# A change to a kernel

A Trainium2 kernel in raw Bass. Each change is traced through the code before it is run; then its result is given, and at the end why.

## The inputs

From the reference program:

~~~python
D_MODEL = 1024
BATCH = 1
SEQ = 256
DEPTH = 2
HEAD_DIM = 64
HEADS_A = 8
HEADS_B = 8
HEADS_C = 8
WIDTH = HEADS_A * HEAD_DIM
N_BRANCH = 3
ROPE_DIM = HEAD_DIM // 4
ROPE_THETA = 500000.0
MOBA_BLOCK = 256
MOBA_TOPK = 3
MOBA_Q_CHUNK = 32
IDX_HEADS = 8
IDX_DIM = 64
DSA_TOPK_MAX = 256
Q_BLOCK = 128
RMS_EPS = 1e-6
SECTION_SIZES = (
    WIDTH, WIDTH, WIDTH, WIDTH,
    WIDTH, WIDTH, WIDTH, WIDTH,
    WIDTH, WIDTH, WIDTH, WIDTH,
    IDX_HEADS * IDX_DIM, IDX_DIM, IDX_HEADS,
    HEADS_C,
    N_BRANCH * D_MODEL,
)
D_IN = sum(SECTION_SIZES)
SPLIT_POINTS = tuple(int(v) for v in np.cumsum(SECTION_SIZES)[:-1])
GRID_W = 64
CTX_LEN = 256
N_FOURIER_GROUPS = 4
FOURIER_GROUP_DIM = D_MODEL // 8
FOURIER_WIDTH = N_FOURIER_GROUPS * FOURIER_GROUP_DIM
N_SGU_HEADS = 4
SGU_HEAD_DIM = D_MODEL // 8
SGU_WIDTH = N_SGU_HEADS * SGU_HEAD_DIM
CHUNK = 128
EVEN_IN_WIDTH = FOURIER_WIDTH + 2 * SGU_WIDTH
EVEN_OUT_WIDTH = FOURIER_WIDTH + SGU_WIDTH
NA_HEADS = 16
def setup_inputs(seed=0):
    out = dict(first_inputs(seed))
    for name, value in second_inputs(seed + 1).items():
        if name != "x":
            out[name + "_2"] = value
    return out
def setup_inputs(seed=0):
    import zlib
    import numpy as np
    out = dict(_drawn_inputs(seed))
    spreads = {}
    factors = {'norm_gain': 3.842,
     'even_b_s_2': 3.418,
     'odd_q_g_2': 8.0,
     'odd_k_g_2': 8.0,
     'odd_rpb_2': 38.052,
     'ffn_conv_b_2': 8.0}
    for name, (base, spread) in spreads.items():
        noise = np.random.default_rng([zlib.crc32(name.encode()), seed]).standard_normal(out[name].shape)
        drawn = base * np.exp(spread * noise) if base else spread * noise
        out[name] = __import__('jax').numpy.asarray(drawn.astype(out[name].dtype))
    for name, factor in factors.items():
        out[name] = (out[name] * factor).astype(out[name].dtype)
    return out
~~~

## The kernel

This version passes the check below. Parts that the changes do not touch are left out, as marked.

~~~python
from contextlib import ExitStack
import numpy as np
import concourse.bass as bass
from concourse import mybir
F32 = mybir.dt.float32
F32R = mybir.dt.float32r
ALU = mybir.AluOpType
ACT = mybir.ActivationFunctionType
AX = mybir.AxisListType
P = 128
D = 1024
KC = D // P
SEQ = 256
CTX = 256
DEPTH = 2
# ... lines 16 to 18 left out
K_IDX0 = Q_IDX0 + 512
W_IDX0 = K_IDX0 + HD
MERGE0 = W_IDX0 + 16
D_FF = 2816
FC = D_FF // P
# ... lines 24 to 29 left out
DMA_SCRATCH = 16 * 1024
SBUF_BYTES = 224 * 1024
SLOTS = 4
UNIT = 2048
BANKS = 3
# ... lines 35 to 37 left out
AHEAD = 2
ROWS = {}
# ... lines 40 to 42 left out
    ROWS[_name] = _n
    _n += _count
VROWS = 384
# ... lines 46 to 85 left out
class Steps:
# ... lines 87 to 90 left out
        self.part = "start"
        self.layer = 0
    def step(self, *names):
        self.count[self.part] += 1
        for name in names:
            self.names[(self.part, name)] = self.count[self.part]
        return 1
# ... lines 98 to 108 left out
    def latest(self, *names):
        if self.part == "end":
            return max(self.at(x.lstrip("<"), before=x[0] == "<") for x in names)
        n = [self.known.get(("layer", x.lstrip("<")), 0) - (self.total("layer") if x[0] == "<" else 0) for x in names]
        return self.layer * self.total("layer") + (self.total("layer") + self.total("start") + max(n))
    def at(self, name, before=False):
        if before and self.part == "layer":
            return self.layer * self.total("layer") + (self.total("start") + self.known.get(("layer", name), 0))
        for part in (self.part, "layer", "start"):
            if (part, name) in self.known and not (before and part == "end"):
                return self.value(part, self.known[(part, name)])
        assert not self.known, name
        return 1
    def last(self):
        return self.value(self.part, self.count[self.part])
# ... lines 124 to 133 stand in the diff
    units += [("out", i) for i in range(4)]
    return units
BATCHES = [(x, qt, hg) for x in "iabc" for qt in range(2) for hg in range(2)]
def layer_order():
    order, ada = [], [0]
    def ada_unit(n=1):
        for _ in range(n):
            order.append(("ada", ada[0]))
# ... lines 142 to 154 stand in the diff
                order.append(("turn", k - 1, 1))
            if k < len(BATCHES):
                order.append(("scores", k))
        if n >= 5 and n % 2 == 1:
            if 4 <= k - 1 < len(BATCHES):
                order.append(("values", k - 1))
# ... lines 161 to 167 stand in the diff
            order.append(("csum",))
        if n in (3, 5):
# ... lines 170 to 175 stand in the diff
            order.append(("topk", 1, n - 11))
# ... lines 177 to 182 stand in the diff
    return order
ORDER = layer_order()
UNITS = [(kind, i) for what, *rest in ORDER if what == "unit" for kind, i in [rest]]
assert len(UNITS) % SLOTS == 0
JOBS = {}
# ... lines 188 to 196 left out
    order = [("final norm",), ("ctx",)]
# ... lines 198 to 243 left out
    for kind in ("nk", "nv"):
# ... lines 245 to 263 left out
    return 1 if kind in ("nq", "wo", "up1", "down0", "down1") else 2
END_JOBS = {}
# ... lines 266 to 270 left out
    if kind in ("f", "u", "vs", "nq", "nk", "nv"):
# ... lines 272 to 277 left out
def program(nc, ins, out, known):
    with ExitStack() as ctx:
        at = [DMA_SCRATCH]
        def sb(name, shape, dt=F32, offset=None):
            size = 4 * int(np.prod(shape[1:]))
            if offset is None:
                offset = at[0]
                at[0] += (size + 31) // 32 * 32
            return nc.alloc_sbuf_tensor_at(name, shape, dt, offset=offset)
        def bank(name, shape):
            return ctx.enter_context(nc.psum_tensor(name, shape, F32))
        def sem(name):
            return ctx.enter_context(nc.semaphore(name))
        raw = sb("raw", [P, SLOTS, UNIT])
        w_hi = sb("w_hi", [P, SLOTS, UNIT], F32R)
        w_lo = sb("w_lo", [P, SLOTS, UNIT], F32R, offset=DMA_SCRATCH)
        ada_raw = sb("ada_raw", [P, UNIT])
        ident = sb("ident", [P, P])
        ones = sb("ones", [P, P])
        vec = sb("vec", [P, VROWS])
# ... lines 298 to 300 left out
        x_t = sb("x_t", [P, KC, SEQ])
# ... lines 302 to 308 stand in the diff
        v = [sb(f"v{s}", [P, 2, WIDTH]) for s in range(2)]
# ... lines 310 to 314 left out
        turned = sb("turned", [P, 4, SEQ])
        scaled = sb("scaled", [P, 4, SEQ])
# ... lines 317 to 320 left out
        rope = sb("rope", [P, 2, SEQ])
# ... lines 322 to 328 left out
        w_small = sb("w_small", [P, KC, 80])
        w_small_lo = sb("w_small_lo", [P, KC, 80], F32R, offset=small_at)
        w_small_hi = sb("w_small_hi", [P, KC, 80], F32R)
        o_gated = sb("o_gated", [P, 2, 2, P])
# ... lines 333 to 338 stand in the diff
        add_parts = sb("add_parts", [P, 2])
        token_rstd1 = sb("token_rstd1", [P, 2])
        fbias = sb("fbias", [P, DEPTH, 8])
        fbias_now = sb("fbias_now", [P, 8])
        w_f = sb("w_f", [P, 2, 16])
# ... lines 344 to 353 left out
        at[0] = base
# ... lines 355 to 408 left out
        vec_in = qk[0][:, 0:2, :].rearrange("p a b -> p (a b)")[:, 0:VROWS].rearrange("p (a b) -> p a b", a=3)
# ... lines 410 to 412 left out
        bank_s = bank("bank_s", [P, 4, SEQ])
        bank_t = bank("bank_t", [P, 4, P])
        bank_o = bank("bank_o", [P, 512])
        bank_m = bank("bank_m", [P, 512])
        pe_steps, act_steps, dve_steps, pool_steps = (sem(f"{n}_steps") for n in ("pe", "act", "dve", "pool"))
        raw_loaded = [sem(f"raw_loaded{s}") for s in range(SLOTS)]
        ada_loaded = sem("ada_loaded")
        x_loaded = sem("x_loaded")
        consts_loaded = sem("consts_loaded")
        small_loaded = sem("small_loaded")
        stored = sem("stored")
        ctx_loaded = sem("ctx_loaded")
# ... lines 425 to 430 stand in the diff
        def enter(part, layer=0):
            for s in every:
                s.part, s.layer = part, layer
        def loaded(u, layer):
            return layer * (16 * len(UNITS) // SLOTS) + 16 * (u // SLOTS + 1)
# ... lines 436 to 438 left out
        for u, (kind, i) in enumerate(END_UNITS):
# ... lines 440 to 457 left out
        CONSTS = 6
        @block.sync
        def _(sp):
# ... lines 461 to 464 left out
            with sp.Fori(0, DEPTH) as layer:
                enter("layer", layer)
# ... lines 467 to 474 stand in the diff
                    sp.sem_inc(sp_passed, 1)
                    slot = raw[:, u % SLOTS, :]
# ... lines 477 to 481 left out
                    else:
# ... lines 483 to 488 left out
                        elif kind == "qi":
                            src = columns(Q_IDX0 + i * 256, 256)
                        else:
# ... lines 492 to 497 stand in the diff
                        sp.sem_inc(sp_passed, 1)
                        sp.dma_start(ada_raw[:, :].rearrange("p (c n) -> p c n", c=KC),
# ... lines 500 to 533 left out
        def _(pe):
# ... lines 535 to 540 stand in the diff
                        dst = [bank_s[:, 0:2, :], bank_s[:, 2:4, :], bank_o[:, :].rearrange("p (j t) -> p j t", j=2),
# ... lines 542 to 562 stand in the diff
                bank_m_read = []
                for what, *arg in ORDER:
# ... lines 565 to 575 stand in the diff
                        if kind == "out" and i == 0:
                            need.append("merged lo1")
                        for j in range(2 if kind == "branch" else 1):
# ... lines 579 to 584 left out
                            else:
                                pe.wait_ge(act_steps, act_.at(f"empty{b3}", before=k < BANKS))
# ... lines 587 to 603 stand in the diff
                                        for n, (w, a) in enumerate(((wl, ah), (wh, al), (wh, ah))):
                                            last = nc.tensor.matmul(ov[:, m, :], w[:, c, m0:m0 + P], a[:, a0 + c, :],
                                                                    start=c == 0 and n == 0,
                                                                    stop=c == kcs - 1 and n == 2)
                            last.then_inc(pe_steps, pe_.step(f"job{k}", f"unit{u}"))
# ... lines 609 to 614 stand in the diff
                        b3 = (k - BANKS) % len(JOBS)
# ... lines 616 to 626 left out
                    elif what == "ada turn":
# ... lines 628 to 661 stand in the diff
                        for t in range(2):
                            last = nc.tensor.matmul(bank_o[:, t * 16:t * 16 + 16], small_rows[:, t * P:t * P + P],
# ... lines 664 to 740 left out
            for what, *arg in END:
                if what == "unit":
# ... lines 743 to 748 left out
# ... lines 749 to 755 stand in the diff
                        a_ready = [f"h2 lo{tag} {c}" for c in range(KC)]
                    if kind == "eo":
                        ah, al = f_hi, f_lo
# ... lines 759 to 967 left out
        def _(act):
            enter("start")
            act.sem_inc(act_steps, act_.total("layer") or 1)
# ... lines 971 to 973 left out
            act.dma_start(pick[:, :], ins["pick"]).then_inc(consts_loaded, 16)
            act.dma_start(add_parts[:, :], ins["add_parts"]).then_inc(consts_loaded, 16)
# ... lines 976 to 996 stand in the diff
            act.wait_ge(dve_steps, dve_.at("s"))
            for s in range(2):
                nc.scalar.activation(s_cols[:, :, s], s_f[:, s, :], ACT.Copy, scale=0.5
                                     ).then_inc(act_steps, act_.step("s cols"))
# ... lines 1001 to 1016 stand in the diff
                            if kind == "qi":
                                dst = qk[1][:, 2 * i:2 * i + 2, :]
# ... lines 1019 to 1037 left out
                            act.wait_ge(pe_steps, pe_.at(f"job{k}"))
# ... lines 1039 to 1044 stand in the diff
                    elif what == "ada":
# ... lines 1046 to 1048 left out
                        nc.scalar.activation(ada_row[:, i % 2, :], bank_g[k % BANKS][:, 0:256], ACT.Copy
                                             ).then_inc(act_steps, act_.step(f"empty{k}", f"ada row{i}"))
                    elif what == "squares":
# ... lines 1052 to 1072 stand in the diff
                        nc.scalar.activation(small_rows, bank_m[0:80, 0:SEQ], ACT.Copy
                                             ).then_inc(act_steps, act_.step("small rows"))
# ... lines 1075 to 1129 left out
            def high(u):
                n = size(END_UNITS[u][0])
                act.wait_ge(raw_loaded[u % SLOTS], end_value[u])
                act.wait_ge(pe_steps, pe_.at(f"unit{len(UNITS) - SLOTS + u if u < SLOTS else u - SLOTS}",
                                             before=u < SLOTS))
                nc.scalar.activation(w_hi[:, u % SLOTS, 0:n], raw[:, u % SLOTS, 0:n], ACT.Copy
                                     ).then_inc(act_steps, act_.step(f"hi{u}"))
# ... lines 1137 to 1160 left out
            for what, *arg in END:
# ... lines 1162 to 1224 left out
                elif what == "squares":
# ... lines 1226 to 1235 left out
                    for s_ in range(norm_tiles(tag) // 2):
                        nc.scalar.activation(h2[:, c, s_ * SEQ:s_ * SEQ + SEQ], x_streams[s_][:, c, :], ACT.Square
                                             ).then_inc(act_steps, act_.step(f"squares{tag} {c}"))
# ... lines 1239 to 1254 stand in the diff
                            act.wait_ge(dve_steps, dve_.at(f"normed{tag} 1"))
# ... lines 1256 to 1354 left out
        def _(pool):
            enter("start")
            pool.sem_inc(pool_steps, pool_.total("layer") or 1)
            nc.gpsimd.memset(eps[:, :], EPS).then_inc(pool_steps, pool_.step("eps"))
            nc.gpsimd.memset(ones[:, :], 1.0).then_inc(pool_steps, pool_.step("ones"))
            nc.gpsimd.memset(logf[:, :, :], 0.0).then_inc(pool_steps, pool_.step("logf"))
            nc.gpsimd.memset(s_cols[:, :, :], 0.0).then_inc(pool_steps, pool_.step("s cols"))
# ... lines 1362 to 1368 stand in the diff
                    x, = arg
                    src = ki[:, :].rearrange("p (o t) -> p o t", o=1) if x == "ki" else (
# ... lines 1371 to 1373 left out
                    if x == "ki":
# ... lines 1375 to 1382 stand in the diff
            for what, *arg in END:
# ... lines 1384 to 1402 left out
        def _(dve):
            enter("start")
            dve.sem_inc(dve_steps, dve_.total("layer") or 1)
            own = lambda: dve.wait_ge(dve_steps, dve_.last())
# ... lines 1407 to 1414 stand in the diff
            add_squares(3)
# ... lines 1416 to 1421 left out
            with dve.Fori(0, DEPTH) as layer:
                enter("layer", layer)
                def low(u):
                    dve.wait_ge(act_steps, act_.at(f"hi{u}"))
                    nc.vector.tensor_tensor(w_lo[:, u % SLOTS, :], raw[:, u % SLOTS, :],
                                            w_hi[:, u % SLOTS, :].bitcast(F32), ALU.subtract
                                            ).then_inc(dve_steps, dve_.step(f"lo{u}"))
# ... lines 1429 to 1434 stand in the diff
                                      ).then_inc(dve_steps, dve_.step("fbias"))
# ... lines 1436 to 1446 left out
                for what, *arg in ORDER:
                    if what == "unit":
                        kind, i = arg
                        if pending is not None:
                            normalize(pending)
# ... lines 1452 to 1457 stand in the diff
                                continue
                            gb = bank_g[k % BANKS][:, :].rearrange("p (m t) -> p m t", m=2)
# ... lines 1460 to 1483 left out
# ... lines 1484 to 1518 stand in the diff
# ... lines 1519 to 1529 left out
                    elif what == "rope":
# ... lines 1531 to 1541 left out
                        nc.vector.stream_shuffle(turned[:, 0:n, :], buf, [(m + 8) % 16 if m < 16 else m for m in range(32)]
# ... lines 1543 to 1549 stand in the diff
                        nc.vector.tensor_tensor(buf, turned[:, 0:n, :], scaled[:, 0:n, :], ALU.add
                                                ).then_inc(dve_steps, dve_.step("rope " + x))
# ... lines 1552 to 1648 left out
            def low(u):
                n = size(END_UNITS[u][0])
                dve.wait_ge(act_steps, act_.at(f"hi{u}"))
                nc.vector.tensor_tensor(w_lo[:, u % SLOTS, 0:n], raw[:, u % SLOTS, 0:n],
                                        w_hi[:, u % SLOTS, 0:n].bitcast(F32), ALU.subtract
                                        ).then_inc(dve_steps, dve_.step(f"lo{u}"))
# ... lines 1655 to 1677 left out
            for what, *arg in END:
# ... lines 1679 to 1743 left out
                elif what in ("final norm", "mod norm"):
# ... lines 1745 to 1749 left out
                    if tag == "f":
                        dve.wait_ge(pe_steps, pe_.at("spreadf"))
                        for c in range(KC):
                            n = ROWS["final_gain"] + c
                            nc.vector.scalar_tensor_tensor(
                                x_t[:, c, :], x_t[:, c, :], vec[:, n:n + 1],
# ... lines 1756 to 1764 stand in the diff
# ... lines 1765 to 1857 left out
def kernel(**inputs):
# ... lines 1859 to 1867 left out
    rows = np.stack([rpb[:, 4 + r:8 + r, :] for r in range(4)])
# ... lines 1869 to 1871 left out
    def build(known):
        nc = bacc.Bacc("TRN2", target_bir_lowering=False, num_devices=1)
        ins = {n: nc.dram_tensor(n, a.shape, mybir.dt.from_np(a.dtype), kind="ExternalInput").ap()
# ... lines 1875 to 1882 left out
~~~

## The check

Each version is built for the chip and then run in the instruction-level simulator with its race detector on. The run must end, and the outputs must be finite and agree with the reference within bounds. A version can fail by a data race, a semaphore race, a deadlock, NaN or inf, wrong values, a read of memory that it has not written, or a refusal by the build. The simulator fills memory that was never written with NaN and refuses most reads of bytes that still belong to an earlier tile.

## Change 1, to the kernel above

~~~diff
--- before.py
+++ after.py
@@ -124,10 +124,11 @@
     def learned(self):
         return {**self.names, **self.count}
 SETS = {"a": 0, "b": 1, "c": 0}
+UNSCALED = ("qi", "qa", "ka", "va", "vb", "qb", "kb")
 def layer_units():
     units = [("qi", 0), ("qi", 1)]
-    for x in "abc":
-        units += [(s + x, i) for s in "qkvg" for i in range(2)]
+    for s in ("qa", "ka", "va", "vb", "qb", "kb", "ga", "gb", "qc", "kc", "vc", "gc"):
+        units += [(s, i) for i in range(2)]
     for n in range(3):
         for half in range(2):
             units += [("gate", n * 4 + half * 2), ("gate", n * 4 + half * 2 + 1), ("branch", n * 2 + half)]
@@ -142,13 +143,14 @@
             if ada[0]:
                 order.append(("ada turn", ada[0] - 1))
             ada[0] += 1
-    order += [("norm",)]
     for n, (kind, i) in enumerate(layer_units()):
         order.append(("unit", kind, i))
         if n % 2 == 0:
             ada_unit()
         if n == 47:
             order.append(("ada turn", ADA_UNITS - 1))
+        if n == 0:
+            order.append(("sumsq",))
         k = (n - 4) // 2
         if n >= 4 and n % 2 == 0:
             if 4 <= k - 1 < len(BATCHES) and BATCHES[k - 1][1]:
@@ -161,7 +163,7 @@
             if 4 <= k < len(BATCHES):
                 order.append(("turn", k, 0))
         if n == 1:
-            order += [("small",), ("rope", "qi")]
+            order += [("spread",), ("small",), ("rope", "qi")]
         if n == 2:
             order += [("small turn",), ("rope", "ki")]
         if n == 3:
@@ -170,6 +172,8 @@
             order.append(("rope", {3: "qa", 5: "ka"}[n]))
         if n in (11, 13):
             order.append(("rope", {11: "qb", 13: "kb"}[n]))
+        if n in (9, 10):
+            order.append(("h", n - 9))
         if 6 <= n <= 9:
             order.append(("topk", 0, n - 6))
         if 11 <= n <= 14:
@@ -177,6 +181,7 @@
         if n == 43:
             order.append(("merged",))
         if n >= 44:
+            order.append(("x gain", n - 44))
             order.append(("squares", n - 44))
             order.append(("sums", n - 44))
     assert ada[0] == ADA_UNITS
@@ -302,7 +307,10 @@
         base = at[0]
         h_hi = sb("h_hi", [P, KC, SEQ], F32R)
         h_lo = sb("h_lo", [P, KC, SEQ], F32R)
+        o_hi_at = at[0]
         o_hi = sb("o_hi", [P, 12, SEQ], F32R)
+        rope_r = sb("rope_r", [P, 2, SEQ], offset=o_hi_at + 8192)
+        rstd_b = sb("rstd_b", [P, SEQ], offset=o_hi_at + 10240)
         o_lo = sb("o_lo", [P, 12, SEQ], F32R)
         h = sb("h", [P, KC, SEQ])
         qk = [sb(f"qk{s}", [P, 8, SEQ]) for s in range(2)]
@@ -333,6 +341,7 @@
         branch_y = turned[:, 0:2, :]
         pick = sb("pick", [P, 8])
         gain = sb("gain", [P, KC])
+        gain_next = sb("gain_next", [P, KC])
         ada_bias = sb("ada_bias", [P, 48])
         mod_now = sb("mod_now", [P, 48, 2])
         ada_row = sb("ada_row", [P, 2, 256])
@@ -425,6 +434,7 @@
         end_loaded = sem("end_loaded")
         odd_loaded = sem("odd_loaded")
         bias_loaded = [sem(f"bias_loaded{n}") for n in range(3)]
+        x_gained, x_squared, first_lo = sem("x_gained"), sem("x_squared"), sem("first_lo")
         sp_passed, dve_passed, pe_passed = sem("sp_passed"), sem("dve_passed"), sem("pe_passed")
         pe_, act_, dve_, pool_ = (Steps(known.get(n)) for n in ("pe", "act", "dve", "pool"))
         every = (pe_, act_, dve_, pool_)
@@ -467,8 +477,6 @@
                 w_in_l = ins["w_in"][bass.ds(layer, 1)].rearrange("l (c p) n -> (l p) c n", p=P)
                 def columns(c0, n):
                     return w_in_l[:, :, c0:c0 + n]
-                sp.wait_ge(pe_steps, pe_.at("small", before=True))
-                sp.dma_start(w_small[:, :, :], columns(K_IDX0, 80)).then_inc(small_loaded, 16)
                 for u, (kind, i) in enumerate(UNITS):
                     before = (u - SLOTS) % len(UNITS)
                     sp.wait_ge(pe_steps, pe_.at(f"unit{before}", before=u < SLOTS))
@@ -492,6 +500,9 @@
                             section = "abc".index(kind[1]) * 4 + "qkvg".index(kind[0])
                             src = columns(section * WIDTH + i * 256, 256)
                     sp.dma_start(dst, src).then_inc(raw_loaded[u % SLOTS], 16)
+                    if u == 1:
+                        sp.wait_ge(pe_steps, pe_.at("small", before=True))
+                        sp.dma_start(w_small[:, :, :], columns(K_IDX0, 80)).then_inc(small_loaded, 16)
                     if u and u % 2 == 0 or u == len(UNITS) - 1:
                         n = u // 2 if u % 2 else u // 2 - 1
                         sp.wait_ge(pe_steps, pe_.at(f"ada{(n - 1) % ADA_UNITS}", before=n == 0))
@@ -535,6 +546,9 @@
             enter("start")
             pe.sem_inc(pe_steps, pe_.total("layer") or 1)
             pe.wait_ge(x_loaded, 16 * 3)
+            for a in range(3):
+                last = nc.tensor.transpose(bank_t[:, a, :], vec_in[:, a, :], ident[:, :])
+            last.then_inc(pe_steps, pe_.step("vec turned"))
             for b in range(4):
                 for j in range(2):
                     for t in range(2):
@@ -542,21 +556,14 @@
                                bank_m[:, :].rearrange("p (j t) -> p j t", j=2)][b][:, j, t * P:t * P + P]
                         last = nc.tensor.transpose(dst, x_in[:, t, (2 * b + j) * P:(2 * b + j + 1) * P], ident[:, :])
                 last.then_inc(pe_steps, pe_.step(f"x turned{b}"))
-            for a in range(3):
-                last = nc.tensor.transpose(bank_t[:, a, :], vec_in[:, a, :], ident[:, :])
-            last.then_inc(pe_steps, pe_.step("vec turned"))
-            def sum_squares():
-                pe.wait_ge(dve_steps, dve_.at("added3", before=True) if pe_.part == "layer" else dve_.at("added3"))
+            def sum_squares(layer=None):
+                pe.wait_ge(x_squared, layer + 1 if pe_.part == "layer" else DEPTH + 1)
                 for t in range(2):
                     for j in range(2):
                         last = nc.tensor.matmul(bank_m[:, SUM_COL + t:SUM_COL + t + 1],
-                                                qk[1][:, j, t * P:t * P + P], ones[:, 0:1],
+                                                qk[0][:, j, t * P:t * P + P], ones[:, 0:1],
                                                 start=j == 0, stop=j == 1)
                 last.then_inc(pe_steps, pe_.step("sumsq"))
-            pe.wait_ge(consts_loaded, 16 * CONSTS)
-            pe.wait_ge(pool_steps, pool_.at("ones"))
-            pe.wait_ge(act_steps, act_.at("s cols"))
-            pe.wait_ge(dve_steps, dve_.at("added3"))
             with pe.Fori(0, DEPTH) as layer:
                 enter("layer", layer)
                 u = 0
@@ -565,11 +572,14 @@
                     if what == "unit":
                         kind, i = arg
                         s = u % SLOTS
-                        need = [f"lo{u}"]
+                        need = [f"lo{u}"] if u >= AHEAD else []
+                        if u < AHEAD:
+                            pe.wait_ge(first_lo, layer * AHEAD + (u + 1))
                         kcs = 4 if kind == "branch" else KC
                         wh = w_hi[:, s, :].rearrange("p (c n) -> p c n", c=kcs)
                         wl = w_lo[:, s, :].rearrange("p (c n) -> p c n", c=kcs)
-                        if kind in ("qi", "qa") and i == 0:
+                        hh, hl = (o_hi, o_lo) if kind in UNSCALED else (h_hi, h_lo)
+                        if kind == "ga" and i == 0:
                             need.append("h lo1")
                         if kind == "branch" and i % 2 == 0:
                             need.append(f"o lo{7 + 4 * (i // 2)}")
@@ -587,17 +597,26 @@
                             if need:
                                 pe.wait_ge(dve_steps, dve_.latest(*need))
                             need = []
-                            if kind[0] == "v":
+                            if u == 0:
+                                ov = gb[:, :].rearrange("p (m t) -> p m t", m=2)
+                                for c in range(KC):
+                                    pe.wait_ge(x_gained, layer * KC + (c + 1))
+                                    for m in range(2):
+                                        for n, (w, a) in enumerate(((wl, hh), (wh, hl), (wh, hh))):
+                                            last = nc.tensor.matmul(ov[:, m, :], w[:, c, m * P:m * P + P], a[:, c, :],
+                                                                    start=(m, c, n) == (0, 0, 0),
+                                                                    stop=(m, c, n) == (1, KC - 1, 2))
+                            elif kind[0] == "v":
                                 ov = gb[:, :].rearrange("p (t n) -> p t n", t=2)
                                 for t in range(2):
                                     for c in range(KC):
-                                        for n, (a, w) in enumerate(((h_lo, wh), (h_hi, wl), (h_hi, wh))):
+                                        for n, (a, w) in enumerate(((hl, wh), (hh, wl), (hh, wh))):
                                             last = nc.tensor.matmul(ov[:, t, :], a[:, c, t * P:t * P + P], w[:, c, :],
                                                                     start=c == 0 and n == 0,
                                                                     stop=c == KC - 1 and n == 2)
                             else:
                                 ov = gb[:, :].rearrange("p (m t) -> p m t", m=2)
-                                ah, al, a0 = (o_hi, o_lo, 4 * (i // 2)) if kind == "branch" else (h_hi, h_lo, 0)
+                                ah, al, a0 = (o_hi, o_lo, 4 * (i // 2)) if kind == "branch" else (hh, hl, 0)
                                 for m in range(2):
                                     m0 = j * 256 + m * P
                                     for c in range(kcs):
@@ -609,6 +628,8 @@
                         u += 1
                     elif what == "ada":
                         i, = arg
+                        if i == 0:
+                            pe.wait_ge(act_steps, act_.at("s cols"))
                         pe.wait_ge(ada_loaded, layer * (16 * ADA_UNITS) + 16 * (i + 1))
                         pe.sem_inc(pe_passed, 1)
                         k = JOBS[("ada", i, 0)]
@@ -628,34 +649,37 @@
                         i, = arg
                         pe.wait_ge(act_steps, act_.latest(f"ada row{i}", *bank_m_read))
                         if i == 0:
+                            pe.wait_ge(consts_loaded, 16 * CONSTS)
                             pe.wait_ge(dve_steps, dve_.at("mod now", before=True))
                         for m in range(2):
                             n = ADA_COL + 4 * i + 2 * m
                             last = nc.tensor.matmul(bank_m[:, n:n + 2], ada_row[:, i % 2, m * P:m * P + P],
                                                     add_parts[:, :], start=True, stop=True)
                         last.then_inc(pe_steps, pe_.step(f"ada turn{i}"))
-                    elif what == "norm":
-                        sum_squares()
+                    elif what == "sumsq":
+                        pe.wait_ge(pool_steps, pool_.at("ones"))
+                        sum_squares(layer)
+                        bank_m_read = ["root"]
+                    elif what == "spread":
                         pe.wait_ge(dve_steps, dve_.at("token rstd"))
                         for t in range(2):
                             last = nc.tensor.matmul(bank_o[:, t * P:t * P + P],
                                                     token_rstd1[:, t:t + 1].to_broadcast([P, P]), ident[:, :],
                                                     start=True, stop=True)
                         last.then_inc(pe_steps, pe_.step("spread"))
-                        bank_m_read = ["root"]
                     elif what == "small":
                         pe.wait_ge(act_steps, act_.at("root"))
                         pe.wait_ge(dve_steps, dve_.at("small lo"))
                         n = 0
                         for c in range(KC):
-                            for w, a in ((w_small_lo, h_hi), (w_small_hi, h_lo), (w_small_hi, h_hi)):
+                            for w, a in ((w_small_lo, o_hi), (w_small_hi, o_lo), (w_small_hi, o_hi)):
                                 last = nc.tensor.matmul(bank_m[0:80, 0:SEQ], w[:, c, :], a[:, c, :],
                                                         start=n == 0, stop=n == 3 * KC - 1)
                                 n += 1
                         last.then_inc(pe_steps, pe_.step("small"))
                         bank_m_read = ["small rows"]
                     elif what == "small turn":
-                        pe.wait_ge(act_steps, act_.at("small rows"))
+                        pe.wait_ge(act_steps, act_.latest("small rows", "rstd b"))
                         for e in range(2):
                             nc.tensor.matmul(bank_m[64 * e:64 * e + 64, 0:SEQ], ident[0:80, 0:64], small_rows,
                                              start=True, stop=True)
@@ -749,7 +773,10 @@
                     wide = P if down else 256
                     wh = w_hi[:, st, 0:kcs * wide].rearrange("p (c n) -> p c n", c=kcs)
                     wl = w_lo[:, st, 0:kcs * wide].rearrange("p (c n) -> p c n", c=kcs)
-                    pe.wait_ge(dve_steps, dve_.at(f"lo{u}"))
+                    if u < AHEAD:
+                        pe.wait_ge(first_lo, DEPTH * AHEAD + (u + 1))
+                    else:
+                        pe.wait_ge(dve_steps, dve_.at(f"lo{u}"))
                     ah, al, a_ready = h2_hi, h2_lo, None
                     if i == 0 and kind in ("vs", "nq", "up0", "up1"):
                         tag = {"vs": "00", "nq": "10", "up0": "01", "up1": "11"}[kind]
@@ -976,21 +1003,29 @@
             act.dma_start(fbias[:, :, :].rearrange("p l h -> p (l h)"),
                          ins["forget_bias"].rearrange("(o l) h -> o (l h)", o=1).to_broadcast([P, DEPTH * 8])
                          ).then_inc(consts_loaded, 16)
-            for b in range(4):
-                act.wait_ge(pe_steps, pe_.at(f"x turned{b}"))
-                src = [bank_s[:, 0:2, :], bank_s[:, 2:4, :], bank_o[:, :].rearrange("p (j t) -> p j t", j=2),
-                       bank_m[:, :].rearrange("p (j t) -> p j t", j=2)][b]
-                nc.scalar.activation(x_t[:, 2 * b:2 * b + 2, :], src, ACT.Copy).then_inc(act_steps, act_.step("x"))
-            act.wait_ge(act_steps, act_.last())
+            x_banks = [bank_s[:, 0:2, :], bank_s[:, 2:4, :], bank_o[:, :].rearrange("p (j t) -> p j t", j=2),
+                       bank_m[:, :].rearrange("p (j t) -> p j t", j=2)]
             def squares(i):
-                nc.scalar.activation(qk[1][:, 2 * i:2 * i + 2, :], x_t[:, 2 * i:2 * i + 2, :], ACT.Square
+                nc.scalar.activation(qk[0][:, 2 * i:2 * i + 2, :], x_t[:, 2 * i:2 * i + 2, :], ACT.Square
                                      ).then_inc(act_steps, act_.step(f"squares{i}"))
-            for i in range(4):
-                squares(i)
             act.wait_ge(pe_steps, pe_.at("vec turned"))
             nc.scalar.activation(vec[:, :].rearrange("p (a b) -> p a b", a=3), bank_t[:, 0:3, :], ACT.Copy
                                  ).then_inc(act_steps, act_.step("vec"))
             act.wait_ge(act_steps, act_.last())
+            for b in range(4):
+                act.wait_ge(pe_steps, pe_.at(f"x turned{b}"))
+                for j in range(2):
+                    c = 2 * b + j
+                    n = ROWS["norm_gain"] + c
+                    nc.scalar.activation(o_hi[:, c, :], x_banks[b][:, j, :], ACT.Copy, scale=vec[:, n:n + 1]
+                                         ).then_inc(act_steps, act_.step(f"x hi{c}"))
+                if b % 2 == 0:
+                    act.wait_ge(raw_loaded[b // 2], 16)
+                    nc.scalar.activation(w_hi[:, b // 2, :], raw[:, b // 2, :], ACT.Copy
+                                         ).then_inc(act_steps, act_.step(f"hi{b // 2}"))
+            for i in range(4):
+                act.wait_ge(dve_steps, dve_.at(f"x{i}"))
+                squares(i)
             cc = vec[:, ROWS["c"]:ROWS["c"] + 16].rearrange("p (s c) -> p s c", s=2)
             nc.scalar.activation(s_f[:, :, :], cc, ACT.Tanh, scale=0.5).then_inc(act_steps, act_.step("s tanh"))
             act.wait_ge(pool_steps, pool_.at("s cols"))
@@ -1001,16 +1036,18 @@
             with act.Fori(0, DEPTH) as layer:
                 enter("layer", layer)
                 def high(u):
-                    act.wait_ge(raw_loaded[u % SLOTS], loaded(u, layer))
-                    act.wait_ge(pe_steps, pe_.at(f"unit{(u - SLOTS) % len(UNITS)}", before=u < SLOTS))
+                    if u < AHEAD:
+                        act.wait_ge(raw_loaded[u % SLOTS], loaded(u, layer + 1))
+                    else:
+                        act.wait_ge(raw_loaded[u % SLOTS], loaded(u, layer))
+                    act.wait_ge(pe_steps, pe_.at(f"unit{(u - SLOTS) % len(UNITS)}", before=AHEAD <= u < SLOTS))
                     nc.scalar.activation(w_hi[:, u % SLOTS, :], raw[:, u % SLOTS, :], ACT.Copy
                                          ).then_inc(act_steps, act_.step(f"hi{u}"))
                 u = 0
                 for what, *arg in ORDER:
                     if what == "unit":
                         kind, i = arg
-                        if u + AHEAD < len(UNITS):
-                            high(u + AHEAD)
+                        high((u + AHEAD) % len(UNITS))
                         for j in range(2 if kind == "branch" else 1):
                             k = JOBS[(kind, i, j)]
                             gb = bank_g[k % BANKS][:, :].rearrange("p (m t) -> p m t", m=2)
@@ -1039,6 +1076,13 @@
                             if kind[0] == "g":
                                 nc.scalar.activation(dst, gb, ACT.Tanh, scale=0.5).then_inc(
                                     act_steps, act_.step(f"tanh{k}", f"empty{k}"))
+                            elif kind in UNSCALED and kind[0] == "v":
+                                if kind == "va" and i == 0:
+                                    act.wait_ge(dve_steps, dve_.at("token rstd"))
+                                for t in range(2):
+                                    nc.scalar.activation(dst[:, t, :], gb[:, t, :], ACT.Copy,
+                                                         scale=token_rstd1[:, t:t + 1]
+                                                         ).then_inc(act_steps, act_.step(f"empty{k}"))
                             else:
                                 nc.scalar.activation(dst, gb, ACT.Copy).then_inc(act_steps, act_.step(f"empty{k}"))
                         u += 1
@@ -1052,21 +1096,30 @@
                         i, = arg
                         act.wait_ge(dve_steps, dve_.at(f"empty{JOBS[('out', i, 0)]}"))
                         squares(i)
-                    elif what == "norm":
-                        high(0)
+                    elif what == "x gain":
+                        i, = arg
+                        act.wait_ge(dve_steps, dve_.at(f"empty{JOBS[('out', i, 0)]}"))
+                        for c in (2 * i, 2 * i + 1):
+                            nc.scalar.activation(o_hi[:, c, :], x_t[:, c, :], ACT.Copy, scale=gain_next[:, c:c + 1]
+                                                 ).then_inc(act_steps, act_.step(f"x hi{c}"))
+                    elif what == "sumsq":
                         act.wait_ge(pe_steps, pe_.at("sumsq"))
                         nc.scalar.activation(token_root1[:, :], bank_m[:, SUM_COL:SUM_COL + 2], ACT.Sqrt,
                                              scale=1.0 / D, bias=eps[:, 0:1]).then_inc(act_steps, act_.step("root"))
-                        high(1)
                         act.wait_ge(small_loaded, layer * 16 + 16)
                         act.wait_ge(pe_steps, pe_.at("small", before=True))
                         nc.scalar.activation(w_small_hi[:, :, :], w_small[:, :, :], ACT.Copy
                                              ).then_inc(act_steps, act_.step("small hi"))
-                        for half in range(2):
-                            c = slice(4 * half, 4 * half + 4)
-                            act.wait_ge(dve_steps, dve_.at(f"h{4 * half + 3}"))
-                            nc.scalar.activation(h_hi[:, c, :], h[:, c, :], ACT.Copy
-                                                 ).then_inc(act_steps, act_.step(f"h hi{half}"))
+                    elif what == "spread":
+                        act.wait_ge(pe_steps, pe_.at("spread"))
+                        nc.scalar.activation(rstd_b[:, :], bank_o[:, 0:SEQ], ACT.Copy
+                                             ).then_inc(act_steps, act_.step("rstd b"))
+                    elif what == "h":
+                        half, = arg
+                        c = slice(4 * half, 4 * half + 4)
+                        act.wait_ge(dve_steps, dve_.at(f"h{4 * half + 3}"))
+                        nc.scalar.activation(h_hi[:, c, :], h[:, c, :], ACT.Copy
+                                             ).then_inc(act_steps, act_.step(f"h hi{half}"))
                     elif what == "small":
                         act.wait_ge(pe_steps, pe_.at("small"))
                         act.wait_ge(dve_steps, dve_.at("picked", before=True))
@@ -1239,16 +1292,12 @@
                 elif what in ("final norm", "mod norm"):
                     tag = "f" if what == "final norm" else f"{arg[0]}{arg[1]}"
                     tiles = norm_tiles(tag)
-                    if tag == "00":
-                        high(0)
                     col = SUM_COL if tag == "f" else 0
                     act.wait_ge(pe_steps, pe_.at("sumsq" if tag == "f" else f"sumsq{tag}"))
                     nc.scalar.activation(token_root[:, 0:tiles], bank_m[:, col:col + tiles], ACT.Sqrt, scale=1.0 / D,
                                          bias=eps[:, 0:1]).then_inc(act_steps, act_.step(f"root{tag}"))
                     if tag == "f":
                         continue
-                    if tag == "00":
-                        high(1)
                     ly, w = arg
                     for c in range(KC):
                         if c == 1:
@@ -1362,7 +1411,7 @@
             pool.wait_ge(consts_loaded, 16 * CONSTS)
             with pool.Fori(0, DEPTH) as layer:
                 enter("layer", layer)
-                before = "rope kb"
+                before = "rope r"
                 for what, *arg in ORDER:
                     if what != "rope":
                         continue
@@ -1375,8 +1424,8 @@
                         pool.wait_ge(act_steps, act_.at("ki"))
                     else:
                         pool.wait_ge(act_steps, act_.at(f"empty{JOBS[(x, 1, 0)]}"))
-                    pool.wait_ge(dve_steps, dve_.at(before, before=x == "qi"))
-                    nc.gpsimd.tensor_tensor(scaled[:, 0:n, :], src, rope[:, 0:1, :].to_broadcast([P, n, SEQ]), ALU.mult
+                    pool.wait_ge(dve_steps, dve_.at(before))
+                    nc.gpsimd.tensor_tensor(scaled[:, 0:n, :], src, rope_r[:, 0:1, :].to_broadcast([P, n, SEQ]), ALU.mult
                                             ).then_inc(pool_steps, pool_.step("cos " + x))
                     before = "rope " + x
             enter("end")
@@ -1407,8 +1456,32 @@
             plain = lambda: dve.sem_inc(dve_passed, 1)
             def add_squares(i):
                 own()
-                nc.vector.tensor_tensor(qk[1][:, 0:2, :], qk[1][:, 0:2, :], qk[1][:, 2 * i:2 * i + 2, :], ALU.add
-                                        ).then_inc(dve_steps, dve_.step(f"added{i}"))
+                to = qk[0][:, 0:2, :]
+                if i < 3:
+                    nc.vector.tensor_tensor(to, to, qk[0][:, 2 * i:2 * i + 2, :], ALU.add
+                                            ).then_inc(dve_steps, dve_.step(f"added{i}"))
+                else:
+                    nc.vector.tensor_tensor(to, to, qk[0][:, 6:8, :], ALU.add).then_inc(x_squared, 1)
+            def x_low(c, gains):
+                dve.wait_ge(act_steps, act_.at(f"x hi{c}"))
+                nc.vector.scalar_tensor_tensor(o_lo[:, c, :], x_t[:, c, :], gains[:, c:c + 1],
+                                               o_hi[:, c, :].bitcast(F32), ALU.mult, ALU.subtract
+                                               ).then_inc(x_gained, 1)
+            def first_low(u):
+                dve.wait_ge(act_steps, act_.at(f"hi{u}"))
+                nc.vector.tensor_tensor(w_lo[:, u % SLOTS, :], raw[:, u % SLOTS, :],
+                                        w_hi[:, u % SLOTS, :].bitcast(F32), ALU.subtract).then_inc(first_lo, 1)
+            x_banks = [bank_s[:, 0:2, :], bank_s[:, 2:4, :], bank_o[:, :].rearrange("p (j t) -> p j t", j=2),
+                       bank_m[:, :].rearrange("p (j t) -> p j t", j=2)]
+            n = ROWS["norm_gain"]
+            for b in range(4):
+                dve.wait_ge(act_steps, act_.at(f"x hi{2 * b + 1}"))
+                nc.vector.tensor_copy(x_t[:, 2 * b:2 * b + 2, :], x_banks[b]).then_inc(dve_steps, dve_.step(f"x{b}"))
+                own()
+                for c in (2 * b, 2 * b + 1):
+                    x_low(c, vec[:, n:n + KC])
+                if b % 2 == 0:
+                    first_low(b // 2)
             dve.wait_ge(act_steps, act_.at("squares3"))
             add_squares(1)
             add_squares(2)
@@ -1429,6 +1502,8 @@
                 own()
                 nc.vector.tensor_copy(gain[:, :], vec[:, bass.ds(layer * KC + ROWS["norm_gain"], KC)]
                                       ).then_inc(dve_steps, dve_.step("gain"))
+                nc.vector.tensor_copy(gain_next[:, :], vec[:, bass.ds(layer * KC + (ROWS["norm_gain"] + KC), KC)]
+                                      ).then_inc(dve_steps, dve_.step("gain next"))
                 nc.vector.tensor_copy(ada_bias[:, :], vec[:, bass.ds(layer * 48 + ROWS["ada_b"], 48)]
                                       ).then_inc(dve_steps, dve_.step("ada bias"))
                 nc.vector.tensor_copy(fbias_now[:, :], fbias[:, bass.ds(layer, 1), :]
@@ -1452,6 +1527,8 @@
                             pending = None
                         if u + AHEAD < len(UNITS):
                             low(u + AHEAD)
+                        else:
+                            first_low(u + AHEAD - len(UNITS))
                         for j in range(2 if kind == "branch" else 1):
                             k = JOBS[(kind, i, j)]
                             if evacuator(kind) != "dve":
@@ -1484,35 +1561,44 @@
                     elif what == "sums" and arg[0]:
                         dve.wait_ge(act_steps, act_.at(f"squares{arg[0]}"))
                         add_squares(arg[0])
-                    elif what == "norm":
-                        low(0)
+                    elif what == "x gain":
+                        own()
+                        for c in (2 * arg[0], 2 * arg[0] + 1):
+                            x_low(c, gain_next)
+                    elif what == "sumsq":
                         dve.wait_ge(act_steps, act_.at("root"))
                         nc.vector.reciprocal(token_rstd1[:, :], token_root1[:, :]).then_inc(
                             dve_steps, dve_.step("token rstd"))
-                        dve.wait_ge(pe_steps, pe_.at("spread"))
-                        own()
-                        for c in range(KC):
-                            nc.vector.scalar_tensor_tensor(h[:, c, :], x_t[:, c, :], gain[:, c:c + 1],
-                                                           bank_o[:, 0:SEQ], ALU.mult, ALU.mult).then_inc(
-                                dve_steps, dve_.step(f"h{c}"))
-                        own()
-                        for half in range(2):
-                            c = slice(4 * half, 4 * half + 4)
-                            dve.wait_ge(act_steps, act_.at(f"h hi{half}"))
-                            nc.vector.tensor_tensor(h_lo[:, c, :], h[:, c, :], h_hi[:, c, :].bitcast(F32), ALU.subtract
-                                                    ).then_inc(dve_steps, dve_.step(f"h lo{half}"))
-                        low(1)
                         dve.wait_ge(act_steps, act_.at("small hi"))
                         nc.vector.tensor_tensor(w_small_lo[:, :, :], w_small[:, :, :], w_small_hi[:, :, :].bitcast(F32),
                                                 ALU.subtract).then_inc(dve_steps, dve_.step("small lo"))
+                    elif what == "spread":
+                        dve.wait_ge(act_steps, act_.at("rstd b"))
+                        nc.vector.tensor_tensor(rope_r[:, :, :], rope[:, :, :],
+                                                rstd_b[:, :].rearrange("p (o t) -> p o t", o=1).to_broadcast([P, 2, SEQ]),
+                                                ALU.mult).then_inc(dve_steps, dve_.step("rope r"))
+                    elif what == "h":
+                        half, = arg
+                        own()
+                        for c in range(4 * half, 4 * half + 4):
+                            nc.vector.scalar_tensor_tensor(h[:, c, :], x_t[:, c, :], gain[:, c:c + 1],
+                                                           rstd_b[:, :], ALU.mult, ALU.mult).then_inc(
+                                dve_steps, dve_.step(f"h{c}"))
+                        c = slice(4 * half, 4 * half + 4)
+                        own()
+                        dve.wait_ge(act_steps, act_.at(f"h hi{half}"))
+                        nc.vector.tensor_tensor(h_lo[:, c, :], h[:, c, :], h_hi[:, c, :].bitcast(F32), ALU.subtract
+                                                ).then_inc(dve_steps, dve_.step(f"h lo{half}"))
                     elif what == "small turn":
                         dve.wait_ge(pe_steps, pe_.at("small turn"))
                         wf = bank_o[:, 0:32].rearrange("p (t n) -> p t n", t=2)
-                        nc.vector.tensor_scalar(w_f[:, :, 0:8], wf[:, :, 0:8], 8 ** -0.5 * 64 ** -0.5, None, ALU.mult
-                                                ).then_inc(dve_steps, dve_.step("w idx"))
-                        nc.vector.tensor_tensor(w_f[:, :, 8:16], wf[:, :, 8:16],
-                                                fbias_now[:, :].rearrange("p (o n) -> p o n", o=1).to_broadcast(
-                                                    [P, 2, 8]), ALU.add).then_inc(dve_steps, dve_.step("f"))
+                        for t in range(2):
+                            nc.vector.tensor_scalar(w_f[:, t, 0:8], wf[:, t, 0:8], token_rstd1[:, t:t + 1],
+                                                    8 ** -0.5 * 64 ** -0.5, ALU.mult, ALU.mult
+                                                    ).then_inc(dve_steps, dve_.step("w idx"))
+                            nc.vector.scalar_tensor_tensor(w_f[:, t, 8:16], wf[:, t, 8:16], token_rstd1[:, t:t + 1],
+                                                           fbias_now[:, :], ALU.mult, ALU.add).then_inc(
+                                dve_steps, dve_.step("f"))
                         own()
                         nc.vector.tensor_scalar(f_min[:, :, :], w_f[:, :, 8:16], -1.0, None, ALU.mult
                                                 ).then_inc(dve_steps, dve_.step("f neg"))
@@ -1543,7 +1629,7 @@
                                                  ).then_inc(dve_steps, dve_.step("swap"))
                         own()
                         nc.vector.tensor_tensor(turned[:, 0:n, :], turned[:, 0:n, :],
-                                                rope[:, 1:2, :].to_broadcast([P, n, SEQ]), ALU.mult
+                                                rope_r[:, 1:2, :].to_broadcast([P, n, SEQ]), ALU.mult
                                                 ).then_inc(dve_steps, dve_.step("sin"))
                         dve.wait_ge(pool_steps, pool_.at("cos " + x))
                         own()
@@ -1756,9 +1842,6 @@
                                 bank_m[:, 0:SEQ], ALU.mult, ALU.mult
                             ).then_inc(dve_steps, dve_.step(f"x normed{c}"))
                         continue
-                    if tag == "00":
-                        for n in range(AHEAD):
-                            low(n)
                     dve.wait_ge(pe_steps, pe_.at(f"spread{tag}"))
                     for c in range(2):
                         for s_ in range(tiles // 2):
~~~

### Trace

1. Hunks, in order.
 - Unit order: `qa ka va vb qb kb ga gb qc kc vc gc`. `norm` becomes `sumsq` (n=0), `spread` (n=1), `h` (n=9,10) and `x gain` (n=44..47).
 - SBUF: `rope_r` and `rstd_b` lie in `o_hi` at bytes 8192 and 10240; `gain_next` is new, 32 bytes.
 - Semaphores `x_gained`, `x_squared`, `first_lo`.
 - SP: the `w_small` load moves behind unit 1.
 - PE: `vec turned` first, squares in `qk[0]`, unit 0 by chunk, early units on `o_hi`/`o_lo`, start waits moved.
 - ACT: `x hi`, early `high(0)`, `high(1)`, scaled v, `rstd b`.
 - Pool and DVE: rope from `rope_r`, `x_low`, `first_low`, scaled `w_f`.
 - End: `high`/`low` of units 0 and 1 removed.

2. Unit count. 2+24+18+4 = 48, a multiple of 4. `kb` is n=12,13 and `ga` n=14,15; q and k of each set keep their old n. `vb` moves from 14 to 8. The last UNSCALED unit is n=13 and `h` is made at n=9,10, so `h lo1` awaited at `ga` 0 exists. `out` is not in UNSCALED and reads `h_hi`, where `merged lo1` is still awaited.

3. Start, SP against PE. Does unit 0's load wait on something unreachable? `at(before=True)` gives total(start)+known. PE has 5 start steps. After unit 45 come unit46, ada23, ada turn 22, unit47, ada turn 23, five steps, so the load of unit 1 needs 5+(T-5)=T, met by the initial `sem_inc`. Unit 0 needs less. Units 2 and 3 need PE start transposes, which wait only on `x_loaded`. ACT's `act.wait_ge(raw_loaded[b // 2], 16)` closes.

4. Start banks. ACT reads bank b for chunks 2b and 2b+1; DVE waits `x hi{2b+1}` and then copies. `bank_s[:, 0:2, :]` is 2·256·4 = 2048 bytes, one bank, so ACT on b=1 and DVE on b=0 use different banks. PE never returns to them in start. `sumsq` writes `bank_m` only after `x_squared`, which follows x3. Squares go to `qk[0]`, which holds `vec_in`; ACT waited `vec turned` first. DVE reads `vec` gains after `x hi`, itself after `vec`. The place of `x_in` is left out, so it is not judged.

5. `x_gained`. Start gives 8, layer 0 makes 16, layer 1 makes 24. PE waits layer·8+c+1: 1..8, then 9..16. `x_low` waits for ACT's `x hi`, so both halves of the split are covered. `own()` stands between the residual write of `x_t` and `x_low`. `x_squared` is 1, 2, 3; PE waits 1, 2 and, in the end part, 3. `first_lo` is 2, 4, 6; PE waits 1,2 then 3,4 then 5,6. All match.

6. Slots over the back edge. At u=46, `high(0)` waits `loaded(0, layer+1)`: 192+16 in layer 0, with 12 loads per slot, and `unit44` of this layer. SP issues that load after PE unit 44, having passed ada22 at n=44. Neither needs ACT beyond unit 46. Unit 1 likewise needs unit 45. `first_low` waits for the layer's own `hi0`/`hi1`; `w_lo` is in place over `raw`, as `low` works. No cycle.

7. Same at the last layer: value 2·192+16 = 400 must be the first end load of slot 0, and SP must issue it before anything that needs ACT past unit 46. The SP end code and `end_value` are left out. `loaded` with layer 2 continues the count if that load is one DMA. Open, but nothing printed breaks it.

8. Unit 0 matmul flags. `start=(m, c, n) == (0, 0, 0)` clears the written bits over the whole bank. `bank_g` as two m of 256 fp32 is one bank. The first m=1 write finds clear bits and overwrites, then both halves accumulate interleaved. The Trainium skill on PSUM lists exactly this idiom, `first_mm` only on the first matmul with disjoint columns. `stop` has no effect on the bits. Restarting m=1 would have been the fault; it does not.

9. `sumsq`. PE reads `qk[0]`, ACT `root` waits for it, and `qa` overwrites `qk[0]` at unit 2, later on ACT. `qi` goes to `qk[1]` at units 0 and 1, hence the move. In layer 1 `bank_m` is entered after `x_squared` 2, the same point on DVE as the former `added3`, and later on PE. `spread` writes `bank_o` after `token rstd`; `small turn` rewrites `bank_o` after `latest("small rows", "rstd b")`. No collision.

10. Do `rope_r` and `rstd_b` clash with x in `o_hi`? x uses chunks 0..7, bytes 0..8191. `rope_r` is 8192..10239, `rstd_b` 10240..11263, inside 12288. The last earlier readers are PE branch units, finished before `spread`. Last uses are rope kb at n=13 and `h` at n=10. Set c starts its scores at n=28, so chunks 8..11 are written afterwards. Set a's first values are at n=15, behind unit 13 on PE, so chunks 0..3 do not lose unscaled x. At n=44 `x gain` waits for the out job's DVE `empty`, behind every branch matmul.

11. Scaling. q and k carry rstd through both cos and sin in `rope_r`, on DVE and Pool. Pool waits `rope r` before its first use and then the previous rope, which also frees `scaled`. `ki` is roped. v is scaled per token partition by `token_rstd1[:, t:t + 1]`, after `token rstd`. `w idx` and `f` take the token scale, the bias added after. Set c and the gates use normalized `h`. Nothing is left unscaled or scaled twice in printed lines. The mixed PSUM input, pointer scalar and SBUF input are legal on VectorE.

12. `h`. DVE reads `gain`, `x_t` and `rstd_b`, all awaited in `spread`. ACT `h hi` waits `h3`/`h7`; DVE `h lo` waits ACT. `h_hi` was last read by PE out units, before `sumsq`. Whether index scratch aliases `h` at n<11 is in lines left out.

13. `gain_next`. It is written at layer start and read by ACT after the out job. The next rewrite follows `x_low`, which waited for ACT's read. In layer 1 it takes rows norm_gain+16.., within the 384 rows that ACT filled; the product is unused.

14. Moved waits. `consts_loaded` stands before `add_parts`, `s cols` before ada 0, `ones` before the sum. `at` falls back to the start part for `s cols` and `ones`. `ident` was awaited with `x_loaded`.

15. End. `sum_squares()` waits `x_squared` 3, after the last `x_low` on the FIFO VectorE, so engine work behind the final norm is ordered. An end DMA over `o_hi` or `qk[0]` could be a hazard, but its lines are left out.

16. Weighing. No fault follows from the printed lines. The riskiest access is the early `high(0)` across the back edge into the end part, closed within the layers by `loaded(u, layer + 1)` with `pe_.at("unit44")`. Next is the overlay in `o_hi`, closed by the unit order. What remains is unseen aliases and the SP end order. The forecast is a pass.

Verdict before the run: it passes the check (chance of passing: 73 in 100).

### Result

The version passed the check. It also gave the right result on a Trainium2 chip.

## Why change 1 passed

A near version failed with a data race:

~~~text
PsumBankConflict: PSUM bank conflict (core 0): Activation READ(bank_o) and the earlier DVE READ(bank_o) both use PSUM bank 6, partitions 0-31, and nothing orders them: the earlier instruction is DVE instruction #27 and engine Activation is only synchronized with DVE instructions through #24.
Prior Instruction I-12521 : DVE TensorTensor wait:S[pe_steps]>=R[DVE_tmp_12518] out=[dt.float32@rope_r_63_set:[[512, 128], [1, 512]]] in=[dt.float32@rope_81_set:[[512, 128], [1, 512]], dt.float32@bank_o_set:[[512, 128], [0, 2], [1, 256]]] op=AluOpType.mult  update:S[dve_steps]++1
[cut]
~~~

From that version to this one:

~~~diff
--- before.py
+++ after.py
@@ -680,6 +680,5 @@
                         bank_m_read = ["small rows"]
                     elif what == "small turn":
-                        pe.wait_ge(act_steps, act_.at("small rows"))
-                        pe.wait_ge(dve_steps, dve_.at("rope r"))
+                        pe.wait_ge(act_steps, act_.latest("small rows", "rstd b"))
                         for e in range(2):
                             nc.tensor.matmul(bank_m[64 * e:64 * e + 64, 0:SEQ], ident[0:80, 0:64], small_rows,
@@ -1575,11 +1574,10 @@
                                                 ALU.subtract).then_inc(dve_steps, dve_.step("small lo"))
                     elif what == "spread":
-                        dve.wait_ge(pe_steps, pe_.at("spread"))
+                        dve.wait_ge(act_steps, act_.at("rstd b"))
                         nc.vector.tensor_tensor(rope_r[:, :, :], rope[:, :, :],
-                                                bank_o[:, 0:SEQ].rearrange("p (o t) -> p o t", o=1).to_broadcast([P, 2, SEQ]),
+                                                rstd_b[:, :].rearrange("p (o t) -> p o t", o=1).to_broadcast([P, 2, SEQ]),
                                                 ALU.mult).then_inc(dve_steps, dve_.step("rope r"))
                     elif what == "h":
                         half, = arg
-                        dve.wait_ge(act_steps, act_.at("rstd b"))
                         own()
                         for c in range(4 * half, 4 * half + 4):
~~~

The place where the near version broke was the evacuation of `bank_o` after `spread`. PE writes the broadcast rstd there, and two things need it: ScalarE's copy into `rstd_b`, and VectorE's product for `rope_r`.

In the near version both engines read the bank itself. VectorE waited `pe_.at("spread")` and read `bank_o[:, 0:SEQ]`; ScalarE waited on the same PE step. Neither waited for the other. The message names that pair: DVE instruction #27, the TensorTensor into `rope_r`, against the Activation READ, both on PSUM bank 6, with Activation synchronized only through #24.

The passing version has ScalarE alone read the bank after `spread`. VectorE waits `act_.at("rstd b")` and reads `rstd_b` in SBUF. PE reuses `bank_o` in `small turn` only after `act_.latest("small rows", "rstd b")`. VectorE's next read of `bank_o`, for `w_f`, waits for PE's `small turn`, so it also follows ScalarE's read.

The deciding rule, from the message and the Trainium skill's page on PSUM, is that two engines may not use one bank in the same partitions unordered, two reads included. The skill page measured a ScalarE read with a VectorE read as an error on the chip. The near version itself was not run on a chip, as far as is shown.

The trace in hindsight. The forecast was right. Step 9 touched the deciding place, but closed only PE's rewrite of `bank_o`. Step 4 asked whether ScalarE and VectorE read one bank together in the start part, but no step asked it for `bank_o` after `spread`, and step 16 ranked the early `high(0)` as the riskiest access.

Step 12 says "`gain`, `x_t` and `rstd_b`, all awaited in `spread`". The DVE branch of `spread` waits only `act_.at("rstd b")`, which follows PE's `spread` and through it `token rstd`, so `gain` is covered there, and again by the `own()` in `h`.

Recounted and correct: 48 units, 5 PE start steps, values 208 and 400, bytes 8192 to 11263, n=15 and n=28.

Steps 4, 7, 12 and 15 left doubts on unprinted lines, and step 14's "`ident` was awaited with `x_loaded`" rests on them too. The pass shows that none of these broke the checked run.

To carry over. When a change makes a PSUM result feed two engines, check that their reads of that bank are ordered with each other, not only with the matmul before and after; here one engine copies it to SBUF and the other waits for that copy.
